# A change to a kernel

A Trainium2 kernel in raw Bass. Each change is traced through the code before it is run; then its result is given, and at the end why.

## The inputs

From the reference program:

~~~python
D_MODEL = 1024
BATCH = 1
SEQ = 256
DEPTH = 1
MEM_LEN = 256
NORM_EPS = 1e-6
SSD_HEAD_DIM = 64
SSD_HEADS = D_MODEL // SSD_HEAD_DIM
SSD_INNER = SSD_HEADS * SSD_HEAD_DIM
SSD_GROUPS = 4
SSD_HEADS_PER_GROUP = SSD_HEADS // SSD_GROUPS
SSD_STATE = 128
SSD_CONV = 4
SSD_CHUNK = 128
SSD_CONV_CH = SSD_INNER + 2 * SSD_GROUPS * SSD_STATE
FOX_HEAD_DIM = 128
FOX_HEADS = D_MODEL // FOX_HEAD_DIM
FOX_INNER = FOX_HEADS * FOX_HEAD_DIM
Q_BLOCK = 128
N_BRANCH = 2
IN_SPLITS = (SSD_INNER, SSD_CONV_CH, SSD_HEADS, FOX_INNER, FOX_INNER, FOX_INNER, FOX_HEADS, N_BRANCH * D_MODEL)
IN_COLS = sum(IN_SPLITS)
X_HEADS = 4
X_HEAD_DIM = D_MODEL // X_HEADS
N_EXPERTS = 32
TOP_K = 4
D_EXPERT = D_MODEL
SWIGLU_ALPHA = 1.702
SWIGLU_LIMIT = 7.0
EXPERT_BLOCK = 128
kernel_name = 'hybrid_ssd_fox_moe_layer'
~~~

The reference program's inputs, by name, type and shape:

~~~text
x: float32 [1, 256, 1024]
mem: float32 [1, 256, 1024]
norm_mix_g: float32 [1, 1024]
w_in: float32 [1, 1024, 8216]
conv_w: float32 [1, 4, 2048]
conv_b: float32 [1, 2048]
dt_bias: float32 [1, 16]
a_log: float32 [1, 16]
d_skip: float32 [1, 16]
ssd_norm_g: float32 [1, 1024]
w_ssd_branch: float32 [1, 1024, 1024]
b_forget: float32 [1, 8]
w_fox_branch: float32 [1, 1024, 1024]
b_gates: float32 [1, 2, 1024]
w_out: float32 [1, 1024, 1024]
norm_cross_g: float32 [1, 1024]
norm_mem_g: float32 [1, 1024]
w_cross_q: float32 [1, 1024, 1024]
w_cross_kv: float32 [1, 1024, 2048]
w_cross_o: float32 [1, 1024, 1024]
norm_ffn_g: float32 [1, 1024]
w_router: float32 [1, 1024, 32]
b_router: float32 [1, 32]
w_expert_in: float32 [1, 32, 1024, 2048]
b_expert_in: float32 [1, 32, 2048]
w_expert_out: float32 [1, 32, 1024, 1024]
b_expert_out: float32 [1, 32, 1024]
norm_final_g: float32 [1024]
~~~

## The kernel

This version passes the check below. Parts that the changes do not touch are left out, as marked.

~~~python
from contextlib import ExitStack
import numpy as np
import concourse.bass as bass
from concourse import mybir
D = 1024
S = 256
P = 128
KT = D // P
TB = S // P
SSD_H, SSD_P = 16, 64
SSD_G = 4
FOX_H = 8
X_H, X_D = 4, 256
NE, TOPK = 32, 4
# ... lines 15 to 19 left out
EARLY = 5
# ... lines 21 to 27 left out
def layer_program(nc, x, mem, norm_mix_g, w_in, conv_w, conv_b, dt_bias, a_log, d_skip, ssd_norm_g,
# ... lines 29 to 61 left out
    SPLIT = {"u": 0, "yssd": 4, "mu": 8, "merged": 12, "u2": 16}
# ... lines 63 to 66 left out
    PJ = 3
    with ExitStack() as ctx:
        def sb(name, shape, dt=f32):
            return ctx.enter_context(nc.sbuf_tensor(name, shape, dt))
        def sem(name):
            return ctx.enter_context(nc.semaphore(name))
        PAGE = 2048
        arena = sb("arena", [P, 24 * PAGE])
        arena_at = nc.sbuf_base - 4 * 24 * PAGE
        def page(n, count=PAGE, at=0):
            return arena[:, n * PAGE + at:n * PAGE + at + count]
        def tiles(ap, n):
            return ap.rearrange("p (c t) -> p c t", c=n)
        def rounded(name, first, shape):
            return nc.alloc_sbuf_tensor_at(name, shape, f32r, offset=arena_at + 4 * PAGE * first)
        xin = tiles(page(0), TB)
        memin = tiles(page(1), TB)
        xb = tiles(page(2, 16 * 260), 16)
        cbm = tiles(page(4, 1536, 64), SSD_G)
        PT = page(4, 384, 64)
        xc = tiles(page(5, 2 * PAGE), 16)
# ... lines 88 to 94 stand in the diff
        mtmp = tiles(page(0), KT)
        ft = [page(4, 384, 448 + 384 * j) for j in range(2)]
        negc = page(4, 384, 1216)
        kxT, Vx, qx = tiles(page(6), KT), tiles(page(7), TB), tiles(page(20), KT)
        xp = [page(21, 512, 512 * j) for j in range(2)]
        xPT = page(21, 512, 1024)
        w_raw = nc.alloc_sbuf_tensor_at("w_raw", [P, 2, KT, 256], f32, offset=arena_at + 4 * PAGE * 14)
        raw_w = [w_raw[:, j, :, :] for j in range(2)]
        w_hi = rounded("w_hi", 12, [P, 4, KT, P])
        w_lo = rounded("w_lo", 10, [P, 4, KT, P])
        splits = {}
        for name, first in (("A", 16), ("B", 18), ("C", 8)):
            splits[name] = [rounded(f"{name}_{part}", first + j, [P, KT, S]) for j, part in enumerate(("hi", "lo"))]
        A_, B_, C_ = splits["A"], splits["B"], splits["C"]
        muT = tiles(page(20), KT)
        sq = tiles(page(21), KT)
        xtok = tiles(page(21), TB)
        uT = tiles(page(22), KT)
        hT = tiles(page(23), KT)
        b2 = page(23, 1024)
        def w_at(at, n):
            return page(12, n, at)
        xgs, xgT, glu, sig, lin, actT, ys = (w_at(512 * j, 512) for j in range(7))
        sgT, sg = w_at(3584, 256), w_at(3840, 256)
        b1 = page(22)
        outsb = tiles(page(1), TB)
# ... lines 121 to 127 stand in the diff
        prow2 = late[0:16, 1152:1280]
# ... lines 129 to 146 stand in the diff
        gst = sb("gst", [P, TB, SSD_G])
        mx = sb("mx", [P, 2, 2])
        rsum = sb("rsum", [P, 2, 2])
        rinv = sb("rinv", [P, 2, 2])
        iota = sb("iota", [P, 2, NI])
        iotai = sb("iotai", [P, 2, NI], i32)
        islot = sb("islot", [P, 2, NI])
        ifurther = sb("ifurther", [NE, 2, NI])
        fulls = sb("fulls", [NE, MAX_EXTRA])
        rowi = sb("rowi", [P, 1], i32)
        rowf = sb("rowf", [P, 1])
        table_at = iter(range(0, PAGE, 64))
        def table(n, rows=P):
            at = [next(table_at) for _ in range(n)][0]
            return page(20, 64 * n, at)[0:rows, :]
# ... lines 162 to 164 left out
        v8 = sb("v8", [P, TB, 8])
        i8 = sb("i8", [P, TB, 8], u32)
        i8f = sb("i8f", [P, TB, 8])
        smal = sb("smal", [P, TB, 4])
# ... lines 169 to 171 left out
        ec = sb("ec", [NE, 8])
        pe1, pe2, pb2 = table(1, NE), table(1, NE), table(1, NE)
        ipos = by_block(table(2))
        igate = by_block(table(2))
        sel, selb = table(2), table(1)
        meta = sb("meta", [1, NI + 1], i32)
        ps = ctx.enter_context(nc.psum_tensor("ps", [P, 8, 512], f32))
        CW, CB, G_MIX, G_CROSS, G_MEM, G_FFN, G_SSD, B_GATE = 0, 64, 80, 88, 96, 104, 112, 120
        ld_x, ld_mem, ld_prm, ld_small = sem("ld_x"), sem("ld_mem"), sem("ld_prm"), sem("ld_small")
        w_loaded = [sem("w_loaded0"), sem("w_loaded1")]
        w_hi_ready, w_lo_ready = sem("w_hi_ready"), sem("w_lo_ready")
        w_done = sem("w_done")
        a_hi_ready, a_lo_ready = sem("a_hi_ready"), sem("a_lo_ready")
        act_drained, dve_drained = sem("act_drained"), sem("dve_drained")
        consts, ld_skip, dsk_ready = sem("consts"), sem("ld_skip"), sem("dsk_ready")
        pool_chain, dve_chain, act_chain = sem("pool_chain"), sem("dve_chain"), sem("act_chain")
# ... lines 188 to 193 left out
        cum_psum, cum_ready = sem("cum_psum"), sem("cum_ready")
# ... lines 195 to 197 left out
        cb_psum, cb_ready = sem("cb_psum"), sem("cb_ready")
        sb_psum, s_diff, s_exp, s_mt, sy_psum = (sem("sb_psum"), sem("s_diff"), sem("s_exp"),
                                                 sem("s_mt"), sem("sy_psum"))
        y_read, gated, gsq = sem("y_read"), sem("gated"), sem("gsq")
        gms_psum, g_root, gst_ready, g_rows, y_normed = (sem("gms_psum"), sem("g_root"), sem("gst_ready"),
                                                         sem("g_rows"), sem("y_normed"))
# ... lines 204 to 241 left out
            return w_eout[0, expert, 2 * t * P:2 * (t + 1) * P, :].rearrange("(c p) n -> p c n", p=P)
        def e_slot(s, outside=False):
            ap = OUTSIDE[s] if outside and s < XN else page(s)
            return ap if s < 8 else ap.rearrange("p (c n) -> p c n", c=2)
# ... lines 246 to 252 stand in the diff
                            (G_CROSS, norm_cross_g[0].rearrange("(c p) -> c p", p=P)),
                            (G_MEM, norm_mem_g[0].rearrange("(c p) -> c p", p=P)),
                            (G_FFN, norm_ffn_g[0].rearrange("(c p) -> c p", p=P)),
                            (G_SSD, ssd_norm_g[0].rearrange("(c p) -> c p", p=P))):
                sp_.dma_start(prow[at:at + src.shape[0], :], src).then_inc(ld_prm, 16)
            sp_.dma_start(prow2[:, :], b_gates[0].rearrange("b (c p) -> (b c) p", p=P)).then_inc(ld_prm, 16)
            def load(u):
                if u >= 2:
                    sp_.wait_ge(w_lo_ready, 2 * (u - 1))
                sp_.dma_start(raw_w[u % 2], units[u][2].rearrange("(k p) n -> p k n", p=P)).then_inc(w_loaded[u % 2], 16)
            def chunk(item, s):
                if item == 1 and s < XN:
                    sp_.dma_start(e_slot(s, True), e_chunk(1, s)).then_inc(x_loaded[s], 16)
                else:
                    sp_.dma_start(e_slot(s), e_chunk(item, s)).then_inc(e_loaded[s], 16)
            load(0)
            load(1)
            sp_.dma_start(memin, mem[0].rearrange("(b p) d -> p b d", p=P)).then_inc(ld_mem, 16)
            for u in range(2, unit("out", 3)):
                load(u)
            sp_.wait_ge(a_lo_ready, SPLIT["merged"] + 4)
# ... lines 274 to 279 left out
            sp_.wait_ge(w_done, 2 * unit("cq", 3) + 2)
            chunk(0, 8)
            sp_.dma_start(b1[0:NE, :], b_ein[0]).then_inc(ld_b1, 16)
# ... lines 283 to 286 left out
            sp_.wait_ge(xo_psum, X_H)
# ... lines 288 to 293 left out
            sp_.wait_ge(w_done, 2 * NU)
            for item, s in ((0, 10), (0, 11), (1, 3), (1, 4), (1, 5), (1, 6)):
                chunk(item, s)
            sp_.wait_ge(tok_psum, 4)
            sp_.dma_start(b2[0:NE, :], b_eout[0]).then_inc(ld_b2, 16)
            def first_chunks(i, outside):
                for s in range(XN):
                    sp_.wait_ge(e_used, 12 * i + (s + 2))
                    sp_.dma_start(e_slot(s, outside), e_chunk(i + 2, s)).then_inc((x_loaded if outside else e_loaded)[s], 16)
            def last_chunks(i):
                for s in range(XN, 12):
                    sp_.wait_ge(e_used, 12 * i + (s + 2))
                    sp_.dma_start(e_slot(s), e_chunk(i + 1, s)).then_inc(e_loaded[s], 16)
# ... lines 307 to 317 left out
            sp_.wait_ge(e_used, 12 * (NE - 1) + 2)
            sp_.dma_start(gfin, norm_final_g.partition_broadcast(P)).then_inc(ld_g, 16)
            sp_.wait_ge(meta_ready, 1)
            n_items = sp_.value_load(meta[0:1, NI:NI + 1], min_val=NE, max_val=MAX_ITEMS)
            with sp_.If(n_items > NE):
                with sp_.Fori(NE, n_items) as i:
                    e = sp_.value_load(meta[0:1, bass.ds(i, 1)], min_val=0, max_val=NE - 1)
                    for s in range(12):
                        sp_.wait_ge(e_used, 12 * i + (s - 10))
                        sp_.dma_start(e_slot(s), e_chunk(e, s)).then_inc(e_loaded[s], 16)
            for tb in range(TB):
                sp_.wait_ge(out_ready, tb + 1)
                sp_.dma_start(out[0, tb * P:(tb + 1) * P, :], outsb[:, tb, :]).then_inc(stored, 16)
            sp_.wait_ge(stored, 16 * TB)
        @block.gpsimd
        def _(pool):
            done = [0]
            def link(ins):
                done[0] += 1
                ins.then_inc(pool_chain, 1)
                pool.wait_ge(pool_chain, done[0])
            nc.gpsimd.memset(ident[:, :], 0.0).then_inc(pool_chain, 1)
# ... lines 340 to 343 left out
            nc.gpsimd.affine_select(out=ident[:, :], in_=ident[:, :], compare_op=ALU.not_equal, fill=1.0,
# ... lines 345 to 347 left out
            for at in (0, 256):
                nc.gpsimd.affine_select(out=tri[:, at:at + P], in_=tri[:, at:at + P], compare_op=ALU.is_ge,
                                        fill=0.0, base=0, pattern=[[1, P]], channel_multiplier=-1).then_inc(consts, 1)
                nc.gpsimd.affine_select(out=fmask[:, at:at + P], in_=fmask[:, at:at + P], compare_op=ALU.is_ge,
# ... lines 352 to 354 left out
            link(nc.gpsimd.iota(iotai[:, :, :], pattern=[[0, 2], [1, NI]], base=0, channel_multiplier=0))
            nc.gpsimd.tensor_copy(iota[:, :, :], iotai[:, :, :]).then_inc(consts, 1)
            link(nc.gpsimd.iota(rowi[:, :], pattern=[[0, 1]], base=0, channel_multiplier=1))
# ... lines 358 to 367 left out
            pool.dma_start(wdf[:, :, 0:16], win[:, C_DT:C_DT + 16].rearrange("(k p) n -> p k n", p=P)).then_inc(ld_small, 16)
            pool.dma_start(wdf[:, :, 16:24], win[:, C_F:C_F + 8].rearrange("(k p) n -> p k n", p=P)).then_inc(ld_small, 16)
            pool.dma_start(bdf[:, 0:16], dt_bias[0].partition_broadcast(P)).then_inc(ld_small, 16)
            pool.dma_start(bdf[:, 16:24], b_forget[0].partition_broadcast(P)).then_inc(ld_small, 16)
            pool.dma_start(alog[:, :], a_log[0].partition_broadcast(P)).then_inc(ld_small, 16)
            pool.dma_start(brt[:, :], b_router[0].partition_broadcast(P)).then_inc(ld_small, 16)
            pool.dma_start(dall[:, :], d_skip[0].partition_broadcast(P)).then_inc(ld_skip, 16)
            pool.dma_start(wrt[:, :, :], w_router[0].rearrange("(k p) n -> p k n", p=P)).then_inc(ld_small, 16)
            pool.wait_ge(ld_skip, 16)
            for j in range(2):
                rows = slice(64 * j, 64 * (j + 1))
                nc.gpsimd.tensor_copy(dsk[rows, :], dall[rows, j:SSD_H:2]).then_inc(dsk_ready, 1)
                pool.wait_ge(dsk_ready, j + 1)
            pool.wait_ge(ld_small, 16 * 7)
            pool.wait_ge(prm_ready, 1)
            nc.gpsimd.tensor_tensor(wrt[:, :, :], wrt[:, :, :],
                                    prm[:, G_FFN:G_FFN + KT].unsqueeze(2).to_broadcast([P, KT, NE]),
                                    ALU.mult).then_inc(wrt_ready, 1)
# ... lines 386 to 392 stand in the diff
        @block.tensor
        def _(pe):
            mm = nc.tensor.matmul
            idn = ident[:, :]
            def transposes(src, n):
# ... lines 398 to 403 stand in the diff
                            last = nc.tensor.transpose(ps[:, 4 + j, at:at + P], src[:, tb, c * P:(c + 1) * P], idn)
                    last.then_inc(tr_psum, 1)
            def mean_squares(squares, count):
                for tb in range(TB):
                    for c in range(KT):
                        if tb == 0 and c % 2 == 0:
                            pe.wait_ge(squares, count + c // 2 + 1)
                        last = mm(ps[:, 3, 508 + tb:509 + tb], sq[:, c, tb * P:(tb + 1) * P], c_d[:, 0:1],
                                  start=(c == 0), stop=(c == KT - 1))
                last.then_inc(ms_psum, 1)
            def inverse_rows(n):
                pe.wait_ge(st_ready, n + 1)
                for tb in range(TB):
                    last = mm(ps[:, 3, tb * P:(tb + 1) * P], st[:, tb:tb + 1].to_broadcast([P, P]), idn,
                              start=True, stop=True)
                last.then_inc(ms_rows, 1)
            def project(name, n, act, ready=None, between=None):
# ... lines 421 to 428 left out
                for j in range(2):
                    o = ps[:, u % PJ, j * 256:(j + 1) * 256]
                    if name in BY_TOKEN:
                        pe.wait_ge(w_lo_ready, 2 * u + 2)
                        slots, rows = slice(2 * (u % 2), 2 * (u % 2) + 2), slice(j * P, (j + 1) * P)
                        for k in range(KT):
# ... lines 435 to 437 left out
                            last = mm(o, a_lo[:, k, rows], wh, start=False, stop=(k == KT - 1))
                    else:
                        pe.wait_ge(w_lo_ready, 2 * u + j + 1)
                        s = (2 * u + j) % 4
                        for k in range(KT):
# ... lines 443 to 446 left out
                            last = mm(o, w_lo[:, s, k, :], a_hi[:, k, :], start=False, stop=(k == KT - 1))
                        if j == 0:
                            last.then_inc(w_done, 1)
                            if between:
# ... lines 451 to 457 stand in the diff
            nc.tensor.transpose(ps[:, 3, 120:136], prow2[:, :], ident[0:16, 0:16]).then_inc(prm_psum, 1)
            pe.wait_ge(prm_ready, 1)
            mean_squares(tr_squared, 0)
            inverse_rows(0)
            project("xbc", 0, A_, (a_lo_ready, SPLIT["u"], 2))
            pe.wait_ge(ld_mem, 16)
# ... lines 464 to 472 left out
            pe.wait_ge(ld_small, 16 * 7)
            pe.wait_ge(normed, 1)
            pe.wait_ge(tr_copied, 8)
            for k in range(KT):
                last = mm(ps[0:24, 4, 0:S], wdf[:, k, :], uT[:, k, :], start=(k == 0), stop=(k == KT - 1))
# ... lines 478 to 480 left out
            for tb in range(TB):
                last = nc.tensor.transpose(ps[:, 5, 32 * tb:32 * tb + 24], dfT[:, tb * P:(tb + 1) * P], ident[0:24, 0:24])
# ... lines 483 to 485 left out
            for j in range(4):
                tb, half = j // 2, j % 2
                pe.wait_ge(xc_ready, 4 * (half + 1))
                for c in range(4):
                    last = nc.tensor.transpose(ps[:, 4 + j, c * P:(c + 1) * P],
                                               xc[:, 4 * half + c, tb * P:(tb + 1) * P], idn)
# ... lines 492 to 501 left out
            pe.wait_ge(xc_ready, 16)
            for g in range(SSD_G):
                pe.wait_ge(xdt_ready, g + 1)
# ... lines 505 to 514 stand in the diff
                        pe.wait_ge(cb_ready, h + 1)
                    else:
                        pe.wait_ge(s_diff, 2 * (h - 1))
# ... lines 518 to 535 stand in the diff
                running_sum(4, SSD_H + h)
                mm(ps[:, 6 + h % 2, 0:P], qT[:, h, 0:P], kT[:, h, 0:P], start=True, stop=True)
                mm(ps[:, 6 + h % 2, P:384], qT[:, h, P:S], kT[:, h, :], start=True, stop=True).then_inc(f_psum, 1)
            pe.wait_ge(s_diff, 2 * SSD_H)
            pe.wait_ge(y_read, 7)
# ... lines 541 to 543 left out
            scores(0)
            project("gate", 0, A_)
            pe.wait_ge(gsq, KT)
            for tb in range(TB):
                for g in range(SSD_G):
                    for j in range(2):
                        last = mm(ps[:, 5, 4 * tb + g:4 * tb + g + 1], sq[:, 2 * g + j, tb * P:(tb + 1) * P],
# ... lines 551 to 556 stand in the diff
                    at = (g % 2) * S + tb * P
# ... lines 558 to 567 stand in the diff
                    project(*FOX_FILL[h], B_, (a_lo_ready, SPLIT["yssd"], 2))
                if h == 1:
                    pe.wait_ge(y_normed, KT)
                y = h - 1
                pe.wait_ge(f_norm, 2 * h)
# ... lines 573 to 578 stand in the diff
                o = ps[:, 5, 0:S]
                mm(o, V[:, 0, y * P:(y + 1) * P], PT[:, 0:S], start=True, stop=False)
                mm(o[:, P:S], V[:, 1, y * P:(y + 1) * P], PT[:, S:384], start=False, stop=True).then_inc(fo_psum, 1)
            for n in range(2, 4):
                project("ssd", n, B_)
# ... lines 584 to 586 left out
            project("ck", 0, B_, (a_lo_ready, SPLIT["mu"], 2))
# ... lines 588 to 590 left out
            project("ck", 1, B_, between=lambda: mean_squares(squared, 0))
            inverse_rows(2)
            project("ck", 2, B_)
            project("ck", 3, B_)
# ... lines 595 to 597 left out
            for h in range(X_H + 1):
# ... lines 599 to 610 left out
                if h >= 1:
                    pe.wait_ge(x_norm, 2 * h)
                    for m in range(TB):
                        for b in range(TB):
                            at = m * S + b * P
                            last = nc.tensor.transpose(ps[:, 3, at:at + P],
                                                       xp[y % 2][:, b * S + m * P:b * S + (m + 1) * P], idn)
                    last.then_inc(xpt_psum, 1)
                if h < X_H:
                    project("cv", h, B_)
# ... lines 621 to 649 left out
            def pair(n):
# ... lines 651 to 732 left out
            def item(i, outside, loads):
                pe.wait_ge(xgt_ready, i + 1)
                for s in range(8):
                    if s < XN:
                        pe.wait_ge((x_loaded if outside else e_loaded)[s], loads)
                    else:
                        pe.wait_ge(e_loaded[s], 16 * i + 16)
                    for b in range(2):
                        for half in range(2):
                            last = mm(ps[64 * half:64 * (half + 1), b, :], xg_cols[:, s % 4, s // 4, :],
                                      e_slot(s, outside)[:, b * DE + 512 * half:b * DE + 512 * (half + 1)],
                                      start=(s == 0), stop=(s == 7))
                    last.then_inc(h_psum if s == 7 else e_used, 2 if s == 0 else 1)
                    if s == 3:
                        pe.wait_ge(selb_ready, i + 1)
                        for b in range(2):
                            for half in range(2):
                                mm(ps[64 * half:64 * (half + 1), b, :], selb[0:NE, :],
                                   b1[0:NE, b * DE + 512 * half:b * DE + 512 * (half + 1)], start=False, stop=False)
                pe.wait_ge(y_ready, i + 1)
                pe.wait_ge(sgt_ready, i + 1)
                scatter().then_inc(e_used, 1)
                gather(i + 2)
                pe.wait_ge(sg_ready, 2 * i + 2)
                for tb in range(TB):
                    last = nc.tensor.transpose(ps[:, 3, tb * P:(tb + 1) * P], sg[:, tb * P:(tb + 1) * P], idn)
                last.then_inc(sgt_psum, 1)
                gathered_transposes(i + 2)
                pe.wait_ge(act_ready, i + 1)
                for m in range(4):
                    last = nc.tensor.transpose(ps[:, 0, m * P:(m + 1) * P], lin[:, m * P:(m + 1) * P], idn)
                last.then_inc(at_psum, 1)
                pe.wait_ge(at_ready, i + 1)
                pe.wait_ge(sgt_ready, i + 2)
                for s in range(8, 12):
                    pe.wait_ge(e_loaded[s], 16 * i + 16)
                    for c in range(2):
                        k = 2 * (s - 8) + c
                        for half in range(2):
                            last = mm(ps[64 * half:64 * (half + 1), 3, :], at_cols[:, k % 4, k // 4, :],
# ... lines 773 to 787 stand in the diff
            pe.wait_ge(y_ready, n_items + 1)
            scatter(acc_done)
        @block.scalar
        def _(act):
            A = nc.scalar.activation
            done = [0]
            def link(ins):
                done[0] += 1
                ins.then_inc(act_chain, 1)
                act.wait_ge(act_chain, done[0])
# ... lines 798 to 816 left out
            def split_act(name, src, dst, ready, count, step):
                for j in range(4):
                    act.wait_ge(ready, count + step * (j + 1))
                    A(dst[0][:, 2 * j:2 * j + 2, :], src[:, 2 * j:2 * j + 2, :], ACT.Copy).then_inc(a_hi_ready, 1)
# ... lines 821 to 827 left out
            def drain(name, n):
# ... lines 829 to 832 left out
                bank = ps[:, u % PJ, :]
# ... lines 834 to 836 left out
                elif name == "z":
                    ins = A(zs[:, 2 * n:2 * n + 2, :], two, ACT.Silu)
                elif name == "q":
                    ins = A(qT[:, 2 * n:2 * n + 2, :], two, ACT.Copy, scale=FOX_SCALE)
                elif name == "cq":
                    ins = A(qx[:, 2 * n:2 * n + 2, :], two, ACT.Copy, scale=X_SCALE)
                else:
                    for j in range(2):
                        c = 2 * n + j
                        ins = A(gate[:, c, :], bank[:, j * S:(j + 1) * S], ACT.Identity,
# ... lines 847 to 853 left out
            split_act("u", uT, A_, normed_tiles, 0, 1)
# ... lines 855 to 872 left out
            link(A(sp[:, :, :], raw[:, :, :], ACT.Abs))
            link(A(sp[:, :, :], sp[:, :, :], ACT.Exp, scale=-1.0))
            A(alog[:, :], alog[:, :], ACT.Exp).then_inc(df_soft, 1)
            A(sp[:, :, :], sp[:, :, :], ACT.Ln, bias=1.0).then_inc(df_soft, 1)
            drain("z", 1)
            step("z", 2)
            step("z", 3)
# ... lines 880 to 886 stand in the diff
                    c = (h - 3) // 2
                    act.wait_ge(gated, c + 1)
                    A(sq[:, c, :], zs[:, c, :], ACT.Square).then_inc(gsq, 1)
            def exps(h):
                act.wait_ge(f_score, 4 * h + 4)
                t = ft[h % 2]
                A(t[:, 0:P], t[:, 0:P], ACT.Exp, bias=mx[:, h % 2, 0:1], accum_out=rsum[:, h % 2, 0:1]).then_inc(f_exp, 1)
                A(t[:, P:384], t[:, P:384], ACT.Exp, bias=mx[:, h % 2, 1:2], accum_out=rsum[:, h % 2, 1:2]).then_inc(f_exp, 1)
            split_weights(unit("gate", 1))
            exps(0)
            drain("gate", 0)
# ... lines 898 to 904 stand in the diff
            for h in range(1, FOX_H + 1):
# ... lines 906 to 911 stand in the diff
                    act.wait_ge(fo_psum, y)
                A(PT, ps[:, 3, 0:384], ACT.Copy).then_inc(pt_copied, 1)
                drain(*FOX_FILL[h])
                act.wait_ge(fo_psum, y + 1)
                if y == 0:
                    act.wait_ge(a_lo_ready, SPLIT["yssd"] + 4)
# ... lines 918 to 924 left out
            for n in range(4):
                step("fox", n)
                if n == 0:
                    act.wait_ge(w_done, 2 * unit("ssd", 3) + 2)
                    split_act("mu", muT, B_, normed, 2, 0)
# ... lines 930 to 943 left out
            split_act("u2", uT, C_, normed_tiles, 4, 1)
# ... lines 945 to 972 left out
            def tokens(tb):
                for half in range(2):
                    act.wait_ge(tok_psum, 2 * half + 2)
# ... lines 976 to 980 left out
            for tb in range(TB):
                A(em[:, tb, :], lg[:, tb, :], ACT.Exp, bias=smal[:, tb, 0:1]).then_inc(ex_ready, 1)
# ... lines 983 to 1010 left out
        def _(dve):
            V_ = nc.vector
            done = [0]
            def link(ins):
                done[0] += 1
                ins.then_inc(dve_chain, 1)
                dve.wait_ge(dve_chain, done[0])
# ... lines 1018 to 1020 left out
            def split_act(name, src, dst, j):
                dve.wait_ge(a_hi_ready, SPLIT[name] + j + 1)
                pair = slice(2 * j, 2 * j + 2)
                V_.tensor_tensor(dst[1][:, pair, :], src[:, pair, :], dst[0][:, pair, :].bitcast(f32),
                                 ALU.subtract).then_inc(a_lo_ready, 1)
            def apply_norm(n, src, dst, gain, name=None, pair=None):
                dve.wait_ge(ms_rows, n + 1)
                for c in range(KT):
                    ins = V_.scalar_tensor_tensor(out=dst[:, c, :], in0=src[:, c, :],
# ... lines 1030 to 1045 left out
            def split_weights(u):
                if u == NU:
                    return
                for j in range(2):
                    p = 2 * u + j
                    dve.wait_ge(w_hi_ready, p + 1)
                    V_.tensor_tensor(w_lo[:, p % 4, :, :], raw_w[u % 2][:, :, j * P:(j + 1) * P],
                                     w_hi[:, p % 4, :, :].bitcast(f32), ALU.subtract).then_inc(w_lo_ready, 1)
# ... lines 1054 to 1056 left out
            def drain(name, n):
# ... lines 1058 to 1061 left out
                bank = ps[:, u % PJ, :]
                two = bank.rearrange("p (a b) -> p a b", a=2)
                pair = slice(2 * n, 2 * n + 2)
# ... lines 1065 to 1072 left out
                elif name == "ssd":
                    ins = V_.tensor_tensor(merged[:, pair, :], two, gate[:, pair, :], ALU.mult)
                elif name == "fox":
                    link(V_.tensor_tensor(mtmp[:, pair, :], two, gate[:, 8 + 2 * n:10 + 2 * n, :], ALU.mult))
                    ins = V_.tensor_tensor(merged[:, pair, :], merged[:, pair, :], mtmp[:, pair, :], ALU.add)
                else:
                    ins = V_.tensor_tensor(hT[:, pair, :], hT[:, pair, :], two, ALU.add)
# ... lines 1080 to 1091 left out
            def conv(n):
                pair = (2 * n, 2 * n + 1)
                for tap in range(1, 4):
                    for c in pair:
                        if tap == 1:
                            dve.wait_ge(conv_begun, c + 1)
                        else:
                            dve.wait_ge(dve_chain, done[0] - 1 if tap == 2 or c == pair[0] else done[0])
                        ins = V_.scalar_tensor_tensor(out=xc[:, c, :], in0=xb[:, c, 1 + tap:1 + tap + S],
                                                      scalar=prm[:, CW + 16 * tap + c:CW + 16 * tap + c + 1],
                                                      in1=xc[:, c, :], op0=ALU.mult, op1=ALU.add)
# ... lines 1103 to 1121 left out
            for tb in range(TB):
                last = V_.tensor_tensor(raw[:, tb, :], ps[:, 5, 32 * tb:32 * tb + 24], bdf[:, :], ALU.add)
# ... lines 1124 to 1127 left out
            link(V_.scalar_tensor_tensor(out=dt[:, :, :], in0=raw[:, :, 0:16], scalar=0.0, in1=sp[:, :, 0:16],
                                         op0=ALU.max, op1=ALU.add))
            for tb in range(TB):
                V_.scalar_tensor_tensor(out=af[:, tb, 0:16], in0=dt[:, tb, :], scalar=-1.0, in1=alog[:, :],
                                        op0=ALU.mult, op1=ALU.mult)
            V_.scalar_tensor_tensor(out=af[:, :, 16:24], in0=raw[:, :, 16:24], scalar=0.0, in1=sp[:, :, 16:24],
                                    op0=ALU.min, op1=ALU.subtract).then_inc(df_ready, 1)
            for j in range(4):
                tb, half = j // 2, j % 2
                dve.wait_ge(xdt_psum, j + 1)
                V_.tensor_tensor(xdt[:, tb, 512 * half:512 * (half + 1)].rearrange("p (h e) -> p h e", e=64),
                                 ps[:, 4 + j, :].rearrange("p (h e) -> p h e", e=64),
                                 dt[:, tb, 8 * half:8 * half + 8].unsqueeze(2).to_broadcast([P, 8, 64]),
                                 ALU.mult).then_inc(xdt_ready, 1)
# ... lines 1142 to 1162 stand in the diff
                if h >= 3 and h % 2 == 1:
                    c = (h - 3) // 2
                    dve.wait_ge(sy_psum, 2 * c + 2)
                    V_.scalar_tensor_tensor(out=ytmp[c % 2], in0=xc[:, c, :], scalar=dsk[:, c:c + 1],
                                            in1=ps[:, 6 + c % 2, 0:S], op0=ALU.mult, op1=ALU.add).then_inc(y_read, 1)
                    dve.wait_ge(y_read, c + 1)
                    V_.tensor_tensor(zs[:, c, :], ytmp[c % 2], zs[:, c, :], ALU.mult).then_inc(gated, 1)
            def scores(h):
                cp, sc, t = ps[:, 4, :], ps[:, 6 + h % 2, :], ft[h % 2]
                dve.wait_ge(f_psum, h + 1)
                if h >= 2:
                    dve.wait_ge(pt_psum, h - 1)
                V_.scalar_tensor_tensor(out=negc[:, 0:P], in0=cp[:, 0:P], scalar=-1.0, in1=fmask[:, 0:P],
                                        op0=ALU.mult, op1=ALU.add)
                link(V_.scalar_tensor_tensor(out=negc[:, P:384], in0=cp[:, 0:S], scalar=-1.0, in1=fmask[:, P:384],
                                             op0=ALU.mult, op1=ALU.add))
                r = SSD_H + h
                V_.scalar_tensor_tensor(out=t[:, 0:P], in0=sc[:, 0:P], scalar=actok[:, 0, r:r + 1], in1=negc[:, 0:P],
                                        op0=ALU.add, op1=ALU.add).then_inc(f_score, 1)
                V_.scalar_tensor_tensor(out=t[:, P:384], in0=sc[:, P:384], scalar=actok[:, 1, r:r + 1],
                                        in1=negc[:, P:384], op0=ALU.add, op1=ALU.add).then_inc(f_score, 1)
                dve.wait_ge(f_score, 4 * h + 2)
                V_.reduce_max(mx[:, h % 2, 0:1], t[:, 0:P], AX.X, negate=True).then_inc(f_score, 1)
                V_.reduce_max(mx[:, h % 2, 1:2], t[:, P:384], AX.X, negate=True).then_inc(f_score, 1)
            def probabilities(h):
                t = ft[h % 2]
                dve.wait_ge(f_exp, 2 * h + 2)
                link(V_.reciprocal(rinv[:, h % 2, :], rsum[:, h % 2, :]))
                V_.tensor_scalar(t[:, 0:P], t[:, 0:P], rinv[:, h % 2, 0:1], None, ALU.mult).then_inc(f_norm, 1)
                V_.tensor_scalar(t[:, P:384], t[:, P:384], rinv[:, h % 2, 1:2], None, ALU.mult).then_inc(f_norm, 1)
            split_weights(unit("gate", 1))
            dve.wait_ge(s_mt, SSD_H)
            scores(0)
            probabilities(0)
# ... lines 1197 to 1202 stand in the diff
                V_.scalar_tensor_tensor(out=zs[:, c, :], in0=zs[:, c, :], scalar=prm[:, G_SSD + c:G_SSD + c + 1],
# ... lines 1204 to 1210 stand in the diff
                    probabilities(h)
                if h == 1:
                    for j in range(4):
                        split_act("yssd", zs, B_, j)
# ... lines 1215 to 1219 left out
                V_.tensor_tensor(C_[1][:, y, :], ps[:, 5, 0:S], C_[0][:, y, :].bitcast(f32), ALU.subtract).then_inc(yf_lo, 1)
# ... lines 1221 to 1224 left out
            for n in range(4):
                split_weights(unit("fox", n) + 1)
                if n == 0:
                    for j in range(4):
                        split_act("mu", muT, B_, j)
                drain("fox", n)
                if n:
                    split_act("merged", merged, A_, n - 1)
            split_act("merged", merged, A_, 3)
# ... lines 1234 to 1240 left out
            def norm_pair(j):
                for c in (2 * j, 2 * j + 1):
                    ins = V_.scalar_tensor_tensor(out=uT[:, c, :], in0=hT[:, c, :], scalar=prm[:, G_CROSS + c:G_CROSS + c + 1],
                                                  in1=ps[:, 3, 0:S], op0=ALU.mult, op1=ALU.mult)
# ... lines 1245 to 1250 left out
            for j in range(2):
                split_act("u2", uT, C_, j)
# ... lines 1253 to 1259 left out
            for h in range(X_H + 1):
                if h < X_H:
# ... lines 1262 to 1266 left out
                    for b in range(TB):
                        t = xp[h % 2][:, S * b:S * (b + 1)]
                        V_.tensor_scalar(t, t, rinv[:, h % 2, b:b + 1], None, ALU.mult).then_inc(x_norm, 1)
                    step("cv", h)
                if h >= 1:
                    y = h - 1
                    dve.wait_ge(ox_hi, h)
                    V_.tensor_tensor(A_[1][:, 2 * y:2 * y + 2, :].rearrange("p a b -> p (a b)"), ps[:, 4 + y % 2, :],
                                     A_[0][:, 2 * y:2 * y + 2, :].rearrange("p a b -> p (a b)").bitcast(f32),
                                     ALU.subtract).then_inc(ox_lo, 1)
# ... lines 1277 to 1290 left out
            V_.tensor_scalar(smal[:, :, 0], v8[:, :, 0], -1.0, None, ALU.mult).then_inc(top_ready, 1)
# ... lines 1292 to 1304 left out
            V_.scalar_tensor_tensor(out=ec[:, 4:4 + MAX_EXTRA], in0=fulls[:, :], scalar=ec[:, 0:1], in1=tri[0:NE, P:P + MAX_EXTRA],
                                    op0=ALU.is_lt, op1=ALU.mult, accum_out=ec[:, 1:2]).then_inc(extra_ready, 1)
            dve.wait_ge(pos_psum, 1)
            dve.wait_ge(msk_ready, 1)
            V_.scalar_tensor_tensor(out=posm[:, :, :], in0=msk[:, :, :], scalar=-(NO_SLOT + 1.0),
                                    in1=ps[:, 0, 0:2 * NE].rearrange("p (a b) -> p a b", a=2),
                                    op0=ALU.mult, op1=ALU.add).then_inc(posm_ready, 1)
# ... lines 1312 to 1330 left out
            V_.tensor_tensor(pe1[:, :], pe2[:, :], ident[0:NE, 0:NI], ALU.add).then_inc(table_ready, 1)
# ... lines 1332 to 1339 left out
            def bias_row(i):
                V_.tensor_copy(selb[0:NE, :], pe1[:, bass.ds(i, 1)].to_broadcast([NE, SLOTS])).then_inc(selb_ready, 1)
            def gathered_columns(i1):
                dve.wait_ge(xgt_psum, i1)
                V_.tensor_tensor(xgT.rearrange("p (m a j) -> p m a j", m=4, a=2),
                                 ps[:, 2, :].rearrange("p (m a j) -> p m a j", m=4, a=2),
                                 prm[:, G_FFN:G_FFN + KT].rearrange("p (a m) -> p m a", a=2).unsqueeze(3).to_broadcast([P, 4, 2, SLOTS]),
                                 ALU.mult).then_inc(xgt_ready, 1)
# ... lines 1348 to 1355 left out
            with dve.Fori(0, n_items) as i:
                dve.wait_ge(xg_psum, i + 1)
                selection(i + 1, i + 2)
                for tb in range(TB):
                    V_.tensor_scalar(sg[:, P * tb:P * (tb + 1)], islot[:, :, :].rearrange("p a b -> p (a b)"),
                                     ipos[:, tb, bass.ds(i, 1)], igate[:, tb, bass.ds(i, 1)],
                                     ALU.is_equal, ALU.mult).then_inc(sg_ready, 1)
# ... lines 1363 to 1366 left out
                V_.scalar_tensor_tensor(out=lin, in0=lin, scalar=1.0, in1=glu, op0=ALU.add, op1=ALU.mult).then_inc(dve_chain, 1)
                dve.wait_ge(dve_chain, 2 * i + (done[0] + 2))
                dve.wait_ge(sig_ready, i + 1)
                V_.tensor_tensor(lin, lin, sig, ALU.mult).then_inc(act_ready, 1)
# ... lines 1371 to 1373 left out
            for tb in range(TB):
# ... lines 1375 to 1377 left out
                V_.scalar_tensor_tensor(out=outsb[:, tb, :], in0=ps[:, 4 + 2 * tb:6 + 2 * tb, :].rearrange("p a b -> p (a b)"),
                                        scalar=smal[:, tb, 1:2], in1=gfin, op0=ALU.mult, op1=ALU.mult).then_inc(out_ready, 1)
# ... lines 1380 to 1396 left out
~~~

## The check

Each version is built for the chip and then run in the instruction-level simulator with its race detector on. The run must end, and the outputs must be finite and agree with the reference within bounds. A version can fail by a data race, a semaphore race, a deadlock, NaN or inf, wrong values, a read of memory that it has not written, or a refusal by the build. The simulator fills memory that was never written with NaN and refuses most reads of bytes that still belong to an earlier tile.

## Change 1, to the kernel above

~~~diff
--- before.py
+++ after.py
@@ -88,7 +88,7 @@
         zs = tiles(page(8), KT)
         xdt = tiles(page(9), TB)
         qT, kT, V = tiles(page(0), KT), tiles(page(1), KT), tiles(page(7), TB)
-        dm = [page(2, 384, 384 * j) for j in range(3)]
+        dm = [page(2, 384, 384 * j) for j in range(4)]
         ytmp = [page(3, 256, 256 * j) for j in range(2)]
         gate = tiles(page(2, 2 * PAGE), 16)
         merged = tiles(page(5), KT)
@@ -121,7 +121,9 @@
         late = sb("late", [P, PAGE])
         fmask = late[:, 0:384]
         c_g = late[:, 384:512]
-        acT = late[0:24, 512:768]
+        late_at = nc.sbuf_base - 4 * PAGE
+        acT = [nc.alloc_sbuf_tensor_at(f"acT_{part}", [24, S], f32r, offset=late_at + 4 * at)
+               for part, at in (("hi", 512), ("lo", 1792))]
         dfT = late[0:24, 1536:1792]
         wdf = late[:, 768:960].rearrange("p (k n) -> p k n", k=KT)
         prow = late[:, 1024:1152]
@@ -129,18 +131,18 @@
         raw, sp, af = (tiles(late[:, at:at + 48], TB) for at in (1280, 1328, 1376))
         dt = tiles(late[:, 1424:1456], TB)
         alog, dall = late[:, 1456:1472], late[:, 1472:1488]
+        dsk, bdf = late[:, 1488:1496], late[:, 1496:1520]
         OUTSIDE = [late[:, :], page(18), page(19), page(16), page(17), page(14), page(15)]
         XN = len(OUTSIDE)
         gfin = late[:, 0:D]
         ident = sb("ident", [P, P])
+        ident_r = sb("ident_r", [24, 24], f32r)
         tri = sb("tri", [P, 384])
         c_d = sb("c_d", [P, P])
         c_s = sb("c_s", [P, P])
         eps = sb("eps", [P, 1])
         prm = sb("prm", [P, 144])
-        bdf = sb("bdf", [P, 24])
         brt = sb("brt", [P, NE])
-        dsk = sb("dsk", [P, KT])
         wrt = sb("wrt", [P, KT, NE])
         actok = sb("actok", [P, TB, 24])
         st = sb("st", [P, TB])
@@ -246,7 +248,9 @@
         block = ctx.enter_context(nc.Block())
         @block.sync
         def _(sp_):
-            sp_.dma_start(xin, x[0].rearrange("(b p) d -> p b d", p=P)).then_inc(ld_x, 16)
+            for half in range(2):
+                cols = slice(512 * half, 512 * (half + 1))
+                sp_.dma_start(xin[:, :, cols], x[0][:, cols].rearrange("(b p) d -> p b d", p=P)).then_inc(ld_x, 16)
             for at, src in ((CW, conv_w[0].rearrange("k (c p) -> (k c) p", p=P)),
                             (CB, conv_b[0].rearrange("(c p) -> c p", p=P)),
                             (G_MIX, norm_mix_g[0].rearrange("(c p) -> c p", p=P)),
@@ -386,7 +390,7 @@
             pool.wait_ge(cb_ready, SSD_G)
             for h in range(SSD_H):
                 pool.wait_ge(s_exp, h + 1)
-                nc.gpsimd.tensor_tensor(dm[h % 3], dm[h % 3], cbm[:, h // 4, :], ALU.mult).then_inc(s_mt, 1)
+                nc.gpsimd.tensor_tensor(dm[h % 4], dm[h % 4], cbm[:, h // 4, :], ALU.mult).then_inc(s_mt, 1)
             pool.wait_ge(w_done, 2 * NU)
             nc.gpsimd.memset(ys, 0.0).then_inc(y_ready, 1)
             nc.gpsimd.memset(sgT, 0.0).then_inc(sgt_ready, 1)
@@ -398,6 +402,8 @@
                 for j in range(4):
                     if n:
                         pe.wait_ge(tr_copied, 4 * (n - 1) + j + 1)
+                    elif j % 2 == 0:
+                        pe.wait_ge(ld_x, 8 * j + 16)
                     for c in (2 * j, 2 * j + 1):
                         for tb in range(TB):
                             at = (c % 2) * S + tb * P
@@ -451,7 +457,6 @@
                                 between()
                 last.then_inc(w_done, 2 if name in BY_TOKEN else 1)
             pe.wait_ge(consts, 2)
-            pe.wait_ge(ld_x, 16)
             transposes(xin, 0)
             pe.wait_ge(ld_prm, 16 * 8)
             nc.tensor.transpose(ps[:, 3, 0:120], prow[0:120, :], ident[0:120, 0:120])
@@ -505,10 +510,11 @@
                 mm(ps[:, 4 + g, 0:S], xc[:, 8 + g, 0:P], xc[:, 12 + g, :], start=True, stop=True)
                 mm(ps[:, 4 + g, S:384], xc[:, 8 + g, P:S], xc[:, 12 + g, P:S], start=True, stop=True).then_inc(cb_psum, 1)
             project("z", 3, A_)
-            pe.wait_ge(cum_ready, 2)
+            pe.wait_ge(cum_ready, 3)
             def running_sum(bank, r):
-                return mm(ps[:, bank, 0:S], ident[0:24, r:r + 1].to_broadcast([24, P]), acT[0:24, :],
-                          start=True, stop=True)
+                row = ident_r[0:24, r:r + 1].to_broadcast([24, P])
+                mm(ps[:, bank, 0:S], row, acT[0][:, :], start=True, stop=False)
+                return mm(ps[:, bank, 0:S], row, acT[1][:, :], start=False, stop=True)
             for h in range(SSD_H + 2):
                 if h < SSD_H:
                     if h < 2:
@@ -518,18 +524,22 @@
                     running_sum(4 + h % 2, h).then_inc(sb_psum, 1)
                 if h in SSD_FILL:
                     project(*SSD_FILL[h], A_)
-                if h >= 2:
-                    y, c = h - 2, (h - 2) // 2
-                    if y % 2 == 0:
-                        if c < 2:
-                            pe.wait_ge(cb_ready, SSD_G)
-                        else:
-                            pe.wait_ge(y_read, c - 1)
-                    pe.wait_ge(s_mt, y + 1)
-                    o = ps[(y % 2) * 64:(y % 2) * 64 + 64, 6 + c % 2, :]
-                    mm(o[:, 0:S], xdt[:, 0, y * 64:(y + 1) * 64], dm[y % 3][:, 0:S], start=True, stop=False)
-                    mm(o[:, P:S], xdt[:, 1, y * 64:(y + 1) * 64], dm[y % 3][:, S:384],
-                       start=False, stop=True).then_inc(sy_psum, 1)
+                if h >= 3 and h % 2 == 1:
+                    c = (h - 3) // 2
+                    if c < 2:
+                        pe.wait_ge(cb_ready, SSD_G)
+                    else:
+                        pe.wait_ge(y_read, c - 1)
+                    for keys in range(TB):
+                        for y in (2 * c, 2 * c + 1):
+                            if keys == 0:
+                                pe.wait_ge(s_mt, y + 1)
+                            o = ps[(y % 2) * 64:(y % 2) * 64 + 64, 6 + c % 2, :]
+                            x_y = xdt[:, keys, y * 64:(y + 1) * 64]
+                            if keys == 0:
+                                mm(o[:, 0:S], x_y, dm[y % 4][:, 0:S], start=True, stop=False)
+                            else:
+                                mm(o[:, P:S], x_y, dm[y % 4][:, S:384], start=False, stop=True).then_inc(sy_psum, 1)
             def scores(h):
                 if h >= 1:
                     pe.wait_ge(f_score, 4 * h)
@@ -551,6 +561,8 @@
                                   c_g[:, 0:1], start=(j == 0), stop=(j == 1))
             last.then_inc(gms_psum, 1)
             project("gate", 1, A_)
+            pe.wait_ge(y_read, 8)
+            scores(1)
             pe.wait_ge(gst_ready, 1)
             for g in range(SSD_G):
                 for tb in range(TB):
@@ -558,10 +570,7 @@
                     last = mm(ps[:, 3 + 2 * (g // 2), at:at + P], gst[:, tb, g:g + 1].to_broadcast([P, P]), idn,
                               start=True, stop=True)
             last.then_inc(g_rows, 1)
-            pe.wait_ge(y_read, 8)
             for h in range(1, FOX_H + 1):
-                if h < FOX_H:
-                    scores(h)
                 if FOX_FILL[h][0] == "gate":
                     project(*FOX_FILL[h], A_)
                 else:
@@ -573,6 +582,8 @@
                 for j in range(3):
                     last = nc.tensor.transpose(ps[:, 3, j * P:(j + 1) * P], ft[y % 2][:, j * P:(j + 1) * P], idn)
                 last.then_inc(pt_psum, 1)
+                if h + 1 < FOX_H:
+                    scores(h + 1)
                 pe.wait_ge(pt_copied, y + 1)
                 if y >= 1:
                     pe.wait_ge(yf_lo, y)
@@ -773,15 +784,17 @@
                                       e_slot(s)[:, c, 512 * half:512 * (half + 1)],
                                       start=(k == 0), stop=(k == 7))
                     last.then_inc(e_used if s < 11 else y_psum, 1)
-            item(0, False, 16)
+            def two_items(pair):
+                item(2 * pair, False, 16 * pair + 16)
+                item(2 * pair + 1, True, 16 * pair + 16)
+            with pe.Fori(0, EARLY) as pair:
+                two_items(pair)
             pe.wait_ge(ld_b2, 16)
             for j in range(4):
                 mm(ps[:, 4 + j, :], gtT[:, (j // 2) * P:(j // 2 + 1) * P], b2[0:NE, (j % 2) * 512:(j % 2 + 1) * 512],
                    start=False, stop=False, skip_group_check=True)
-            item(1, True, 16)
-            with pe.Fori(1, NE // 2) as pair:
-                item(2 * pair, False, 16 * pair + 16)
-                item(2 * pair + 1, True, 16 * pair + 16)
+            with pe.Fori(EARLY, NE // 2) as pair:
+                two_items(pair)
             with pe.If(n_items > NE):
                 with pe.Fori(NE, n_items) as i:
                     item(i, False, 16 * i - 16 * (NE // 2 - 1))
@@ -880,7 +893,7 @@
             for h in range(SSD_H + 3):
                 if h < SSD_H:
                     act.wait_ge(s_diff, 2 * h + 2)
-                    A(dm[h % 3], dm[h % 3], ACT.Exp).then_inc(s_exp, 1)
+                    A(dm[h % 4], dm[h % 4], ACT.Exp).then_inc(s_exp, 1)
                 if h in SSD_FILL:
                     step(*SSD_FILL[h])
                 if h >= 3 and h % 2 == 1:
@@ -898,7 +911,6 @@
             act.wait_ge(gms_psum, 1)
             A(gst[:, :, :], ps[:, 5, 0:TB * SSD_G].rearrange("p (a b) -> p a b", a=TB), ACT.Sqrt, bias=eps[:, :]).then_inc(g_root, 1)
             step("gate", 1)
-            split_act("yssd", zs, B_, y_normed, 0, 2)
             def gate_sigmoid(branch):
                 tiles_ = slice(8 * branch, 8 * branch + 8)
                 A(gate[:, tiles_, :], gate[:, tiles_, :], ACT.Sigmoid).then_inc(gate_sig, 1)
@@ -906,6 +918,8 @@
                 split_weights(unit(*FOX_FILL[h]) + 1)
                 if h < FOX_H:
                     exps(h)
+                if h == 1:
+                    split_act("yssd", zs, B_, y_normed, 0, 2)
                 y = h - 1
                 act.wait_ge(pt_psum, y + 1)
                 if y >= 1:
@@ -1142,21 +1156,23 @@
             step("z", 2)
             dve.wait_ge(cum_psum, 1)
             V_.tensor_copy(actok[:, :, :], ps[:, 3, 64:128].rearrange("p (a b) -> p a b", a=2)[:, :, 0:24]).then_inc(cum_ready, 1)
-            V_.tensor_copy(acT, ps[0:24, 3, 256:512]).then_inc(cum_ready, 1)
+            link(V_.tensor_copy(acT[0][:, :], ps[0:24, 3, 256:512]))
+            V_.tensor_tensor(acT[1][:, :], ps[0:24, 3, 256:512], acT[0][:, :].bitcast(f32), ALU.subtract).then_inc(cum_ready, 1)
             for g in range(SSD_G):
                 dve.wait_ge(cb_psum, g + 1)
                 V_.tensor_tensor(cbm[:, g, :], ps[:, 4 + g, 0:384], tri[:, :], ALU.mult).then_inc(cb_ready, 1)
             step("z", 3)
             dve.wait_ge(cum_ready, 2)
             dve.wait_ge(dsk_ready, 2)
+            V_.tensor_copy(ident_r[:, :], ident[0:24, 0:24]).then_inc(cum_ready, 1)
             for h in range(SSD_H + 3):
                 if h < SSD_H:
                     dve.wait_ge(sb_psum, h + 1)
-                    if h >= 3:
-                        dve.wait_ge(sy_psum, h - 2)
-                    V_.tensor_scalar(dm[h % 3][:, 0:S], ps[:, 4 + h % 2, 0:S], actok[:, 0, h:h + 1], 0.0,
+                    if h >= 4:
+                        dve.wait_ge(sy_psum, h - 3)
+                    V_.tensor_scalar(dm[h % 4][:, 0:S], ps[:, 4 + h % 2, 0:S], actok[:, 0, h:h + 1], 0.0,
                                      ALU.subtract, ALU.min).then_inc(s_diff, 1)
-                    V_.tensor_scalar(dm[h % 3][:, S:384], ps[:, 4 + h % 2, P:S], actok[:, 1, h:h + 1], 0.0,
+                    V_.tensor_scalar(dm[h % 4][:, S:384], ps[:, 4 + h % 2, P:S], actok[:, 1, h:h + 1], 0.0,
                                      ALU.subtract, ALU.min).then_inc(s_diff, 1)
                 if h in SSD_FILL:
                     step(*SSD_FILL[h])
@@ -1197,6 +1213,7 @@
             dve.wait_ge(g_root, 1)
             V_.reciprocal(gst[:, :, :], gst[:, :, :]).then_inc(gst_ready, 1)
             split_weights(unit("gate", 2))
+            scores(1)
             dve.wait_ge(g_rows, 1)
             for c in range(KT):
                 g = c // 2
@@ -1204,7 +1221,7 @@
                                         in1=ps[:, 3 + 2 * (g // 2), (g % 2) * S:(g % 2) * S + S],
                                         op0=ALU.mult, op1=ALU.mult).then_inc(y_normed, 1)
             for h in range(1, FOX_H + 1):
-                if h < FOX_H:
+                if 1 < h < FOX_H:
                     scores(h)
                 split_weights(unit(*FOX_FILL[h]) + 1)
                 if h < FOX_H:
~~~

### Trace

1. The diff, in order.
 - `dm`: 3 to 4 slots of 384 floats on page 2.
 - `acT`: becomes f32r hi/lo tensors at floats 512 and 1792 of `late`.
 - `dsk` and `bdf` move into `late` at 1488 and 1496; `ident_r` [24,24] f32r is new.
 - Sync: `xin` is loaded by two DMAs of 512 columns, both on `ld_x`.
 - Pool: `dm[h % 4]`.
 - PE `transposes`: wait on `ld_x` of `8 * j + 16` at j = 0 and 2; the single wait of 16 goes.
 - PE: `cum_ready` 3, two-part `running_sum`, SSD products by pairs of heads.
 - PE: `scores(1)` moves before the g rows, later scores run one trip ahead.
 - PE experts: items 0 to 9 before the b2 matmuls.
 - ACT: `dm[h % 4]`; `split_act("yssd")` moves into trip h == 1.
 - DVE: two-part `acT`, `ident_r` copy, 4-slot waits, early `scores(1)`.

2. `dm` slot 3 covers floats 1152 to 1536 of page 2. `xb` covers that range too, and `gate` tiles 4 and 5 later do. Does a conv read `xb` late? DVE runs taps 1 to 3 of the convs itself and waits `conv_begun` before using each tile, ahead of its SSD loop. PE also waits `xc_ready` 16 before the CB products. The gate tiles are drained from projections issued after the SSD loop. This closes.

3. `late` map in floats: fmask 0-384, c_g 384-512, acT hi 512-768, wdf 768-960, prow 1024-1152, prow2 1152-1280, raw/sp/af 1280-1424, dt to 1456, alog to 1472, dall to 1488, dsk to 1496, bdf to 1520, dfT 1536-1792, acT lo 1792-2048. There is no overlap. `late_at = nc.sbuf_base - 4 * PAGE` is taken directly after `late` is allocated, and 4 * 2048 = 8192 bytes is its row. The expert chunk in `OUTSIDE[0]` also overwrites `fmask`, which FOX scores use after `dsk` is last read; the exact load line is left out.

4. First use of `xin`. Sync issues, with no wait between them:
 `for half in range(2): ... sp_.dma_start(xin[:, :, cols], ...).then_inc(ld_x, 16)`.
 The total is 32. PE, with n = 0:
 j = 0: `pe.wait_ge(ld_x, 16)`, then reads c = 0, 1.
 j = 1: no wait, reads c = 2, 3.
 j = 2: 8 * 2 + 16 = 32, reads c = 4, 5.
 j = 3: no wait, reads c = 6, 7.
 Columns 0 to 511 are c = 0 to 3, so the ranges match the halves. Does 16 identify half 0? Both DMAs are in flight on one semaphore. The Trainium skill's DMA page says the semaphore counts up to 16 engines that finish independently, that completion is not FIFO per issuing engine, and that when two DMAs in flight share a semaphore a wait for the first multiple can pass before the first has landed. With 12 increments from half 0 and 4 from half 1, the wait of 16 is met while four engines' share of half 0 is missing. Same sync queue does not repair that. So the wait at j = 0 can be met by different increments.

5. Could another wait ahead of `transposes(xin, 0)` cover it? The printed line before it is `pe.wait_ge(consts, 2)`, which gpsimd raises and which has no link to the x load. `ld_prm` is waited on only after the transposes. Nothing closes it. By contrast, `ld_prm` is waited at 16 * 8 for eight DMAs, `ld_small` at 16 * 7 for seven, and `stored` at 16 * TB for two: full totals. `w_loaded` and `e_loaded` are per slot. The old `ld_x` wait of 16 was the total of one DMA; the new one is a partial total.

6. `cum_ready`: actok gives 1, acT lo gives 2 (after `link` completes acT hi), `ident_r` gives 3. PE waits 3 before `running_sum`. `ident` is ordered before the DVE copy because PE waited `consts` before work leading to `cum_psum`. The lo part reads one PSUM and one SBUF tensor, which is legal. Both matmul operands are f32r, with start on the first part and stop on the second. The ident column is exact in f32r, and hi plus lo restores the sum. This closes.

7. SSD loop. PE acts at odd h from 3 to 17, c = 0 to 7, y = 2c and 2c + 1. Trip 3 waits `s_mt` 1 and 2, and gives `sy_psum` 2. DVE at h = 4 waits 1, at h = 6 waits 3 (PE trip 5 gives 4), at h = 15 waits 12 (PE trip 13 gives 12). PE trip 13 needs `s_mt` 12, so heads 0 to 11 only: no cycle. DVE reuses slot h % 4 after head h - 4 is consumed. The two open groups sit on partitions 0-63 and 64-127 of one bank; the Trainium skill's PSUM page treats groups in different quadrants as independent. `y_read` c - 1 protects bank reuse: c = 7 waits 6, the read of c = 5. Closed.

8. FOX scores. PE `scores(1)` waits `f_score` 4, so bank 4 has been read; bank 7 is free by `y_read` 8. g rows use banks 3 and 5. DVE `scores(1)` needs `f_psum` 2, issued before PE waits `gst_ready`, which DVE gives earlier. Trip h = 1 on PE: `f_norm` 2, transposes of `ft[0]`, `pt_psum` 1, then `scores(2)` waits `f_score` 8. DVE `scores(2)` waits `f_psum` 3 and `pt_psum` 1. Middle trip h = 4: `scores(5)` waits 20, the end of DVE `scores(4)`, whose `f_psum` came in PE trip 3. Trip 6 issues `scores(7)`; trip 7 none. No cycle.

9. ACT `yssd` at h == 1 comes after `exps(1)`, which needs `f_score` 8, already reachable. DVE's yssd split is after `probabilities(1)`, which needs `exps(1)`. This closes.

10. Experts: pairs 0 to 4 use loads 16 to 80, then pairs 5 to 15 use 96 to 256; thresholds per item are unchanged. The b2 products only add with `start=False`. `scatter` and the home of `gtT` are left out, so whether `gtT` survives ten items is not decided here.

11. The later reorderings close by their counts. The fault met first is at the start of the kernel: `ld_x` at 16 with two unordered DMAs feeding it. It also leaves the transposes' reads of half 0 unprotected, but the immediate form is an ambiguous semaphore wait. A semaphore race is forecast; the remaining chance of a pass lies in the detector accepting same-queue increments as ordered.

Verdict before the run: it fails with a semaphore race (chance of passing: 21 in 100).

### Result

The version failed with a semaphore race.

~~~text
SemaphoreRace: PE (I-883) waits for semaphore $100 ld_x >= 16, which can be met by SP (I-63) (incremented it to 16) and also by SP (I-64) (incremented it to 32): on hardware the wait may pass after either.
~~~

## Trying a fix

Steps 4 and 5 found this fault: PE (I-883) is the `ld_x` wait for 16, and SP (I-63) and SP (I-64) are the two half loads of `xin`, both counting on $100 `ld_x`. A repair has to give each half its own semaphore, since waiting for 32 first would lose the early start.

~~~diff
--- before.py
+++ after.py
@@ -181,4 +181,5 @@
         CW, CB, G_MIX, G_CROSS, G_MEM, G_FFN, G_SSD, B_GATE = 0, 64, 80, 88, 96, 104, 112, 120
         ld_x, ld_mem, ld_prm, ld_small = sem("ld_x"), sem("ld_mem"), sem("ld_prm"), sem("ld_small")
+        ld_x_right = sem("ld_x_right")
         w_loaded = [sem("w_loaded0"), sem("w_loaded1")]
         w_hi_ready, w_lo_ready = sem("w_hi_ready"), sem("w_lo_ready")
@@ -251,5 +252,6 @@
             for half in range(2):
                 cols = slice(512 * half, 512 * (half + 1))
-                sp_.dma_start(xin[:, :, cols], x[0][:, cols].rearrange("(b p) d -> p b d", p=P)).then_inc(ld_x, 16)
+                sp_.dma_start(xin[:, :, cols], x[0][:, cols].rearrange("(b p) d -> p b d", p=P)).then_inc(
+                    ld_x_right if half else ld_x, 16)
             for at, src in ((CW, conv_w[0].rearrange("k (c p) -> (k c) p", p=P)),
                             (CB, conv_b[0].rearrange("(c p) -> c p", p=P)),
@@ -404,5 +406,5 @@
                         pe.wait_ge(tr_copied, 4 * (n - 1) + j + 1)
                     elif j % 2 == 0:
-                        pe.wait_ge(ld_x, 8 * j + 16)
+                        pe.wait_ge(ld_x_right if j else ld_x, 16)
                     for c in (2 * j, 2 * j + 1):
                         for tb in range(TB):
~~~

Each wait for 16 now names the full total of the one DMA that feeds its semaphore, so j = 0 and 1 read only landed columns 0 to 511, and j = 2 and 3 read the rest. One semaphore more is taken. A left-out wait on `ld_x` would now cover only half 0, though none is likely. The larger risk is a fault hidden so far in the moved FOX scores, the shared floats of `late` or the ten early items, whose counts closed in the trace. Chance of passing: 73 in 100.

The patched version passed the check.

The run confirms the patch cures the fault: each half of `xin` has its own semaphore, and both waits are for a full 16. It gives up no overlap and no part of the change, and no other printed wait needs mending; it was not run on a chip. "whose counts closed in the trace" is too wide: step 10 left `gtT` undecided, and step 3 lacked the expert load line. On left-out `ld_x` waits the forecast guessed. "has to give each half its own semaphore" is too strict as well: a sync wait for `ld_x` 16 before the second load is issued would also order its increments after the counted ones, but it would hold that load back.

## Why change 1 failed

The deciding rule stands in the Trainium skill's DMA page: a load's 16 increments come from engines that finish independently, so a partial total of two loads in flight does not show that either has landed. Before the change one DMA was the only increment, so 16 was its full total. A chip could be harmed: PE could transpose columns 0 to 511 before all had landed. That page reports stale reads from this pattern on trn2.

The trace in hindsight. The forecast before the run was right, and steps 4 and 5 decided it. The recounts hold: eight `ld_prm` loads, seven `ld_small` loads, `sy_psum` 12 after PE trip 13, `f_score` 20 before `scores(5)`.

The patched version keeps every other part of the change, so the check raised nothing against the `dm`, `acT`, FOX and expert edits. That includes the survival of `gtT` in step 10, which rested on left-out lines; none of it was run on a chip. Step 2 also leaned on the left-out contents of `SSD_FILL`, and step 6 on left-out `consts` increments for `ident`. The doubt in step 11 about same-queue increments is settled by the message: the detector does not accept them as ordered.

To carry over. When one DMA load is split so that a consumer can start on the first part, check that no wait for a partial total sits on a semaphore that both loads in flight increment. Issue from the same queue does not order their completion increments.
